# A change to a kernel

A Trainium2 kernel in raw Bass. Each change is traced through the code before it is run; then its result is given, and at the end why.

## The inputs

From the reference program:

~~~python
D_MODEL = 1024
BATCH = 1
SEQ = 512
DEPTH = 2
N_MIX_HEADS = 16
HEAD_DIM = D_MODEL // N_MIX_HEADS
N_HEADS_DIL = 6
DILATED_PAIRS = ((128, 1), (512, 4), (2048, 16))
N_HEADS_DIFF = 4
DIFF_QK_DIM = HEAD_DIM // 2
N_HEADS_SB = 6
D_MIX = (N_HEADS_DIL + N_HEADS_DIFF + N_HEADS_SB) * HEAD_DIM
IN_SIZES = (N_HEADS_DIL * HEAD_DIM,) * 3 + (N_HEADS_DIFF * 2 * DIFF_QK_DIM,) * 2 + (N_HEADS_DIFF * HEAD_DIM,) + (N_HEADS_SB * HEAD_DIM,) * 3
D_IN = sum(IN_SIZES)
D_FF = 2816
Q_BLOCK = 128
NORM_EPS = 1e-6
N_NORMS = 6
D_MIX_2 = D_MODEL
HG_WIDTH = D_MIX_2 // 2
HG_HEAD_DIM = 128
HG_HEADS = HG_WIDTH // HG_HEAD_DIM
HG_CHUNK = 64
NSA_WIDTH = D_MIX_2 - HG_WIDTH
NSA_HEAD_DIM = 64
NSA_HEADS = NSA_WIDTH // NSA_HEAD_DIM
NSA_KV_GROUPS = 2
NSA_HPG = NSA_HEADS // NSA_KV_GROUPS
CMP_BLOCK = 32
CMP_STRIDE = 16
CMP_HIDDEN = 128
SLC_BLOCK = 64
SLC_TOPK = 16
SLC_LOCAL = 2
WINDOW = 512
Q_BLOCK_2 = 64
N_BUCKETS = 32
MAX_DISTANCE = 128
ALPHA = (2.0 * DEPTH) ** 0.25
def setup_inputs(seed=0):
    out = dict(first_inputs(seed))
    for name, value in second_inputs(seed + 1).items():
        if name != "x":
            out[name + "_2"] = value
    return out
def setup_inputs(seed=0):
    import zlib
    import numpy as np
    out = dict(_drawn_inputs(seed))
    spreads = {}
    factors = {'diff_subln_gain': 3.321,
     'hg_lb_param_2': 4.544,
     'hg_norm_w_2': 8.0,
     'cmp_pos_k_2': 64.0,
     'cmp_pos_v_2': 47.011,
     'rel_bias_2': 8.0}
    for name, (base, spread) in spreads.items():
        noise = np.random.default_rng([zlib.crc32(name.encode()), seed]).standard_normal(out[name].shape)
        drawn = base * np.exp(spread * noise) if base else spread * noise
        out[name] = __import__('jax').numpy.asarray(drawn.astype(out[name].dtype))
    for name, factor in factors.items():
        out[name] = (out[name] * factor).astype(out[name].dtype)
    return out
~~~

## The kernel

This version passes the check below. Parts that the changes do not touch are left out, as marked.

~~~python
from contextlib import ExitStack
import math
import numpy as np
import concourse.bass as bass
from concourse import mybir
F32 = mybir.dt.float32
F32R = mybir.dt.float32r
BF16 = mybir.dt.bfloat16
ALU = mybir.AluOpType
ACT = mybir.ActivationFunctionType
AX_X = mybir.AxisListType.X
P = 128
S = 512
NT = S // P
D = 1024
KD = D // P
FF = 2816
KF = FF // P
DEPTH = 2
# ... lines 20 to 26 left out
EPS_LN = 1e-5
ALPHA = (2.0 * DEPTH) ** 0.25
DIL, DIFF, SB = 6, 4, 6
DH = 64
# ... lines 31 to 33 left out
HG = 4
NSA = 8
# ... lines 36 to 50 left out
def build(nc, t):
    ctx = ExitStack()
    with ctx:
        bank = [ctx.enter_context(nc.psum_tensor(f"bank{i}", [P, 512], F32)) for i in range(8)]
# ... lines 55 to 59 left out
        xT = at("xT", 0, [P, KD, S])
        yT = at("yT", 4096, [P, KD, S])
        hH = at("hH", 8192, [P, KD, S], F32R)
        hL = at("hL", 12288, [P, KD, S], F32R)
# ... lines 64 to 70 left out
        M = 27136
        guH = at("guH", M, [P, KF, S], F32R)
# ... lines 73 to 75 left out
        gfull = at("gfull", M + 2 * KF * S, [P, 2, S])
        MW = ((nc.sbuf_usable_end - base) // 4 - M - S) // 16 * 16
# ... lines 78 to 80 left out
        acc = at("acc", M + MW, [P, S])[:, :]
# ... lines 82 to 84 left out
        def sem(name):
            nsem[name] = ctx.enter_context(nc.semaphore(name))
            return nsem[name]
# ... lines 88 to 90 left out
        slots_done = sem("slots_done")
        xsq_ready = sem("xsq_ready")
        xsq_summed = sem("xsq_summed")
        acc_steps = sem("acc_steps")
        stat_ready = sem("stat_ready")
        g_scaled = sem("g_scaled")
        h_hi = sem("h_hi")
# ... lines 98 to 103 left out
        sq_ready = sem("sq_ready")
        sq_used = sem("sq_used")
        ln_ready = sem("ln_ready")
        rs_ready = sem("rs_ready")
        t_ready = sem("t_ready")
        x_ready = sem("x_ready")
        h_ready = sem("h_ready")
# ... lines 111 to 134 left out
        z_cum = sem("z_cum")
        z_parts = sem("z_parts")
        z_w = sem("z_w")
        z_pv = sem("z_pv")
        d_sq = sem("d_sq")
        d_sum = sem("d_sum")
        d_rs = sem("d_rs")
# ... lines 142 to 147 stand in the diff
        c_act = sem("c_act")
        c_out = sem("c_out")
        c_done = sem("c_done")
        c_norm = sem("c_norm")
        c_zero = sem("c_zero")
        c_half = sem("c_half")
        c_turn = sem("c_turn")
# ... lines 155 to 180 left out
        sq = sc.take(2 * S).rearrange("p (b s) -> p b s", b=2)
        lnv = sc.take(S)
        rs = sc.take(S)
        tmp = sc.take(2 * S).rearrange("p (b s) -> p b s", b=2)
# ... lines 185 to 188 left out
        onesD, blk64, negL, ident, negones = (mats[:, i, :] for i in (MEAN, HEAD_MEAN, NEG_FROM, IDENT, NEG1))
        def slot_sem(eng, n, i=0, per=0):
            eng.wait_ge(slot_in[n % NSLOT], i * (16 * per // NSLOT) + 16 * (n // NSLOT + 1))
        def landed(eng, n, i=0, per=0):
            eng.wait_ge(w_lo, i * per + (n + 1))
        spares = set()
        def parts_of(n, per=0):
# ... lines 196 to 198 left out
        def product(eng, out, n, c0, c1, hi, lo, first, last, per=0):
# ... lines 200 to 203 left out
        def load(eng, n, src, width, i=0, per=0):
# ... lines 205 to 207 left out
        def stream(eng, layer, arr, first, count, n0, width):
# ... lines 209 to 211 left out
            if loops:
                with eng.Fori(0, loops) as i:
# ... lines 214 to 223 left out
        def hi(eng, n, width=WIDE, i=0, per=0):
# ... lines 225 to 227 left out
            if per or (n >= NSLOT and n not in spares):
                eng.wait_ge(slots_done, i * per + (n - NSLOT + 1))
            eng.activation(parts_of(n, per)[0][:, 0:width], ring[:, n % NSLOT, 0:width], ACT.Copy).then_inc(w_hi, 1)
        def lo(eng, n, width=WIDE, i=0, per=0):
# ... lines 232 to 235 left out
            eng.tensor_tensor(l[:, 0:width], ring[:, n % NSLOT, 0:width], h[:, 0:width],
                              ALU.subtract).then_inc(w_lo, 1)
# ... lines 238 to 244 left out
        def add_squares(eng, r, m, i=0, per=0):
            eng.wait_ge(sq_ready, i * per + (8 * r + m + 1))
            if m == 0:
                eng.tensor_copy(acc, sq[:, 0, :]).then_inc(sq_used, 1)
                return
            if m == KD - 1:
                eng.wait_ge(stat_ready, 2 * r + 2)
                eng.sem_inc(sq_used, 1)
                return
            eng.wait_ge(sq_used, i * per + (8 * r + m + 2))
            eng.tensor_tensor(acc, acc, sq[:, m % 2, :], ALU.add).then_inc(sq_used, 1)
        def sum_x_squares(eng, p):
            eng.wait_ge(xsq_ready, 8 * p + 8)
            eng.tensor_reduce(acc, yT[:, :, :].rearrange("p c s -> p s c"), AX_X, ALU.add).then_inc(xsq_summed, 1)
        def pe_stat_out(eng, r):
            eng.wait_ge(sq_used, 8 * r + 7 + 2)
            eng.matmul(bank[6][:, :], onesD, acc, start=True, stop=False, skip_group_check=True)
            eng.wait_ge(sq_ready, 8 * r + 8)
            eng.matmul(bank[6][:, :], onesD, sq[:, 1, :], start=False, stop=True,
                       skip_group_check=True).then_inc(stat_ready, 1)
        def pe_stat_in(eng, p, columns=False):
            eng.wait_ge(xsq_summed, p + 1)
            if columns:
                for tile in range(NT):
                    eng.matmul(bank[7][:, tile:tile + 1], acc[:, tile * P:(tile + 1) * P],
                               onesD[:, 0:1], start=True, stop=True, skip_group_check=True)
            eng.matmul(bank[6][:, :], onesD, acc, start=True, stop=True).then_inc(stat_ready, 1)
        def act_root(eng, q, eps, on=6):
            if on == 6:
                eng.wait_ge(stat_ready, q + 1)
            else:
                eng.wait_ge(sq_used, 8 * q + 8 + 2)
            eng.activation(lnv, bank[on][:, :], ACT.Ln, bias=eps).then_inc(ln_ready, 1)
            eng.wait_ge(ln_ready, q + 1)
            eng.activation(rs, lnv, ACT.Exp, scale=-0.5).then_inc(rs_ready, 1)
        def act_split(eng, xr, gains, squares):
            for m in range(KD):
                if xr is None:
                    eng.wait_ge(x_in[m // 2], 16 if m // 2 else 32)
                else:
                    eng.wait_ge(x_ready, xr + m + 1)
                if gains is None:
                    eng.activation(hH[:, m, :], xT[:, m, :], ACT.Copy).then_inc(h_hi, 1)
                else:
                    eng.activation(hH[:, m, :], xT[:, m, :], ACT.Copy, scale=gains[:, m:m + 1]).then_inc(h_hi, 1)
                if squares:
                    eng.activation(yT[:, m, :], xT[:, m, :], ACT.Square).then_inc(xsq_ready, 1)
        def rest(eng, h0, m, gains):
            eng.wait_ge(h_hi, h0 + m + 1)
            if gains is None:
                eng.tensor_tensor(hL[:, m, :], xT[:, m, :], hH[:, m, :], ALU.subtract).then_inc(h_ready, 1)
            else:
                eng.scalar_tensor_tensor(hL[:, m, :], xT[:, m, :], gains[:, m:m + 1], hH[:, m, :],
                                         ALU.mult, ALU.subtract).then_inc(h_ready, 1)
        def scaled(eng, n, m, g):
            if n + m >= 2:
                eng.wait_ge(x_ready, n + m - 1)
            eng.scalar_tensor_tensor(tmp[:, m % 2, :], yT[:, m, :], g[:, m:m + 1], rs,
                                     ALU.mult, ALU.mult).then_inc(t_ready, 1)
        def moved(eng, n, m, b):
            eng.wait_ge(t_ready, n + m + 1)
            if b is None:
                eng.tensor_tensor(xT[:, m, :], xT[:, m, :], tmp[:, m % 2, :], ALU.add).then_inc(x_ready, 1)
            else:
                eng.tensor_scalar(xT[:, m, :], tmp[:, m % 2, :], b[:, m:m + 1], None, ALU.add).then_inc(x_ready, 1)
        def dve_post(eng, q, n, g, h0=None, gains=None, b=None):
            eng.wait_ge(rs_ready, q + 1)
            scaled(eng, n, 0, g)
            for m in range(KD + 1):
                if m < KD:
                    moved(eng, n, m, b)
                if m + 1 < KD:
                    scaled(eng, n, m + 1, g)
                if m >= 1 and h0 is not None:
                    rest(eng, h0, m - 1, gains)
        def pair_of(eng, n, h0, banks=(0, 2)):
            landed(eng, n + 1)
            for kc in range(KD):
                eng.wait_ge(h_ready, h0 + kc + 1)
                for u, out in enumerate(bank[b][:, :] for b in banks):
                    mm = product(eng, out, n + u, kc * P, (kc + 1) * P, hH[:, kc, :], hL[:, kc, :],
# ... lines 326 to 332 stand in the diff
                for kc in range(KD):
                    mm = product(eng, bank[k + 2 * u][:, :], n, kc * P, (kc + 1) * P,
                                 hH[:, kc, :], hL[:, kc, :], kc == 0, kc == KD - 1, per)
                mm.then_inc(slots_done, 1)
            if n0:
                eng.wait_ge(g_free, KF * c + 1)
                pair_of(eng, n0, h0)
            eng.wait_ge(g_free, KF * c + 2)
            slot(0, 1, 0)
            if stat is not None:
                pe_stat_in(eng, stat)
            slot(0, 1, 1)
            with eng.Fori(1, KF // 2) as i:
                for k in range(2):
                    eng.wait_ge(g_free, i * 2 + (KF * c + k + 1))
                    for u in range(2):
                        slot(i, k, u, 4)
            n1 = n0 + 2 * KF
# ... lines 351 to 360 stand in the diff
                                     guH[:, kc, :], guL[:, kc, :], kc == 0, kc == KF - 1)
                        kc += 1
# ... lines 363 to 371 stand in the diff
                    eng.wait_ge(sq_ready, i * per + (8 * q + m - 1))
                    eng.wait_ge(y_done, i * per + (8 * q + m + 1))
            return wait
        def ln_free(q):
            def wait(eng, m, i=0, per=0):
                eng.wait_ge(y_done, i * per + (8 * q + m + 1))
            return wait
        def act_y(eng, r, n1, per_tile, m, i=0, per=0):
            eng.wait_ge(slots_done, i * (per * per_tile) + (n1 + per_tile * (m + 1)))
            eng.wait_ge(sq_used, i * per + (8 * r + m + 1))
            eng.activation(sq[:, m % 2, :], bank[4 + m % 2][:, :], ACT.Square).then_inc(sq_ready, 1)
        def dve_y(eng, r, m, i=0, per=0):
            add_squares(eng, r, m, i, per)
            dst = yT[:, m, :] if per == 0 else yT[:, bass.ds(i * per + m, 1), :].rearrange("p a s -> p (a s)")
            eng.tensor_copy(dst, bank[4 + m % 2][:, :]).then_inc(y_done, 1)
        def dve_ys(eng, r):
            dve_y(eng, r, 0)
            with eng.Fori(0, 3) as i:
# ... lines 390 to 392 left out
        def act_silu(eng, c, n0, stat=None):
            def silu(k, i=0):
                if stat is None:
                    eng.wait_ge(g_free, i * 2 + (KF * c + k + 1))
                    eng.wait_ge(slots_done, i * 4 + (n0 + 2 * k + 1))
                    src = bank[k][:, :]
                else:
                    eng.wait_ge(g_scaled, i * 2 + (KF * c + k + 1))
                    src = tmp[:, k, :]
                eng.activation(tmp[:, k, :], src, ACT.Silu).then_inc(silu_ready, 1)
# ... lines 403 to 405 left out
            if stat is not None:
                act_root(eng, stat, EPS_RMS)
# ... lines 408 to 411 left out
            with eng.Fori(1, KF // 2) as i:
                for k in range(2):
                    silu(k, i)
                    hi(eng, n0 + 2 * k + 2, WIDE, i, 4)
                    hi(eng, n0 + 2 * k + 3, WIDE, i, 4)
            eng.preload_act_table_set(EXP_LN)
        def pool_silu(eng, n0):
            for k in range(0 if n0 else 1, 4):
                lo(eng, n0 + 2 + k)
# ... lines 421 to 427 stand in the diff
                        hi(eng, n1 + 3 * m + s + 2, WIDE, i, 3 * per)
                    take(m, i, per)
            with eng.Fori(0, KD // 2 - 1) as i:
                pair(i, 2)
# ... lines 432 to 437 stand in the diff
                for s in range(6):
                    lo(eng, n1 + s + 2, WIDE, i, 6)
            for s in range(6):
                lo(eng, n1 + 3 * (KD - 2) + s + 2, WIDE)
        def act_ffn(eng, c, r, n0, q):
            act_silu(eng, c, n0, q)
            act_down(eng, n0 + 2 * KF, lambda m, i, per: act_y(eng, r, n0 + 2 * KF, 3, m, i, per))
            act_root(eng, q + 1, EPS_RMS)
        def pool_ffn(eng, n0):
            pool_silu(eng, n0)
            pool_down(eng, n0 + 2 * KF)
        def dve_ffn(eng, c, n0, scaled):
            steps = 3 if scaled else 2
            with eng.Fori(0, KF // 2) as i:
                for k in range(2):
                    g = steps * (KF * c + k)
                    full, up = gfull[:, k, :], bank[2 + k][:, :]
                    at_h, at_l = (v[:, bass.ds(i * 2 + k, 1), :].rearrange("p a s -> p (a s)") for v in (guH, guL))
                    if scaled:
                        eng.wait_ge(slots_done, i * 4 + (n0 + 2 * k + 1))
                        eng.tensor_tensor(tmp[:, k, :], bank[k][:, :], rs, ALU.mult).then_inc(g_scaled, 1)
                    eng.wait_ge(slots_done, i * 4 + (n0 + 2 * k + 2))
                    if scaled:
                        eng.tensor_tensor(full, up, rs, ALU.mult).then_inc(gsteps, 1)
# ... lines 462 to 464 left out
                    eng.wait_ge(silu_ready, i * 2 + (KF * c + k + 1))
                    eng.tensor_tensor(full, tmp[:, k, :], up, ALU.mult).then_inc(gsteps, 1)
# ... lines 467 to 469 left out
                    eng.tensor_tensor(at_l, full, at_h, ALU.subtract).then_inc(g_free, 1)
# ... lines 471 to 475 left out
        def pe_proj_T(eng, n0, a, z, banks, h0=None, stat=None):
            j = a
            if h0 is not None:
                pair_of(eng, n0, h0, banks[0:2])
                j = a + 2
            for j in range(j, z):
# ... lines 482 to 485 left out
                for kc in range(KD):
                    mm = product(eng, bank[banks[j % len(banks)]][:, :], n, kc * P, (kc + 1) * P,
                                 hH[:, kc, :], hL[:, kc, :], kc == 0, kc == KD - 1)
                mm.then_inc(slots_done, 1)
                if stat is not None and j == 2:
                    pe_stat_in(eng, stat, columns=True)
# ... lines 492 to 495 left out
        def dve_proj_T(eng, j):
            eng.wait_ge(slots_done, (n_in + j if j < T_FIRST else late_slot(j - T_FIRST)) + 1)
            p = T_ORDER[j]
            eng.scalar_tensor_tensor(projT[:, p, :], bank[j % 3 if j < T_FIRST else 6][:, :], T_SCALES[p], rs,
                                     ALU.mult, ALU.mult).then_inc(tp_free, 1)
        def pe_late(eng, half):
# ... lines 502 to 508 left out
            if part:
                mm.then_inc(slots_done, 1)
# ... lines 511 to 520 left out
        def pe_proj_N(eng, n0, banks, w=512, per=(2, 2, 2, 2), taken=None):
            kc = 0
            for s, count in enumerate(per):
# ... lines 524 to 536 left out
                mm.then_inc(slots_done, 1)
        def dve_proj_N(eng, n0, banks, dst, w=512, slots=4, scale=None):
            eng.wait_ge(slots_done, n0 + slots)
            for b in range(NT):
                if scale is None:
                    eng.tensor_copy(dst[:, b, :], bank[banks[b]][:, 0:w]).then_inc(vp_free, 1)
                else:
                    eng.tensor_scalar(dst[:, b, :], bank[banks[b]][:, 0:w], scale[:, b:b + 1], None,
                                      ALU.mult).then_inc(vp_free, 1)
# ... lines 546 to 549 left out
        PR = 12
        prob = [sc.take(S) for _ in range(4)]
        probT = sc.take(4 * S * 2).rearrange("p (b j s) -> p b j s", b=2, j=NT)
        stat = sc.take(64)
# ... lines 554 to 634 left out
        def dve_soft(eng):
# ... lines 636 to 664 left out
            for u in range(len(units) + LAG + 2):
# ... lines 666 to 669 left out
                if u < len(units):
                    pair, i = units[u]
                    w = (i + 1) * P
                    for k in range(first_map[u], len(maps)):
# ... lines 674 to 679 left out
                        eng.tensor_tensor_reduce(prob[k % PR][:, 0:w], bank[k % 4][:, 0:w],
                                                 tab1[:, 2 * pair + g, S - w:S], 1.0, 3.0e38, ALU.add, ALU.min,
                                                 stat[:, k % PR:k % PR + 1]).then_inc(p_max, 1)
                if 1 <= u <= len(units):
                    post(u - 1)
        def act_soft(eng):
            def back(u):
                pair, i = units[u]
                for g in range(2):
# ... lines 689 to 691 left out
                    eng.activation(probT[:, g, 0:i + 1, i * P:(i + 1) * P],
                                   bank[TURNED[g]][:, 0:(i + 1) * P].rearrange("p (j s) -> p j s", j=i + 1),
                                   ACT.Copy).then_inc(p_back, 1)
            def take(pair):
                eng.wait_ge(o_ready, pair + 1)
                b = bank[HEADS_OUT][:, :]
                if pair < DIL // 2:
                    eng.activation(OUT_H[pair], b, ACT.Copy).then_inc(o_hi, 1)
                else:
                    if pair > DIL // 2:
                        eng.wait_ge(d_sum, pair - DIL // 2)
                    eng.activation(dsq, b, ACT.Square).then_inc(d_sq, 1)
            def root(n):
# ... lines 705 to 707 left out
                eng.activation(lnv, bank[3 + 3 * n][:, :], ACT.Ln, bias=EPS_RMS).then_inc(d_rs, 1)
                eng.wait_ge(d_rs, 2 * n + 1)
                eng.activation(lnv, lnv, ACT.Exp, scale=-0.5).then_inc(d_rs, 1)
            for u in range(len(units) + LAG + 1):
                if u < len(units):
                    w = (units[u][1] + 1) * P
                    for k in range(first_map[u], len(maps)):
# ... lines 715 to 717 left out
                        eng.activation(prob[k % PR][:, 0:w], prob[k % PR][:, 0:w], ACT.Exp, scale=-1.0,
                                       bias=stat[:, k % PR:k % PR + 1],
                                       accum_out=stat[:, 16 + k % PR:17 + k % PR]).then_inc(p_exp, 1)
# ... lines 721 to 729 left out
        def pool_diff(eng):
            for n in range(2):
# ... lines 732 to 735 left out
                eng.tensor_tensor(OUT_L[m], dfull[:, n, :], OUT_H[m], ALU.subtract).then_inc(d_out, 1)
# ... lines 737 to 741 left out
        def pe_stick(eng):
            def z(h):
# ... lines 744 to 746 left out
                for a in (0, 1, 3, 2):
                    c0, c1 = zcols(a, a * P, S)
                    eng.matmul(zb(h, a)[:, c0:c1], projT[lo:lo + DH, kk, a * P:(a + 1) * P],
                               projT[lo:lo + DH, q, a * P:S], start=(a != 3), stop=False,
                               skip_group_check=True)
# ... lines 752 to 785 left out
        def dve_stick(eng):
            def take(pair):
                eng.wait_ge(o_hi, DIL // 2 + pair + 1)
                eng.tensor_tensor(OUT_L[5 + pair], bank[7][:, :], OUT_H[5 + pair],
                                  ALU.subtract).then_inc(o_taken, 1)
            def softplus(h, a):
                c0, c1 = zcols(a, a * P, S)
                sp = softp[:, h % 2, triangle(a):triangle(a) + c1 - c0]
                eng.scalar_tensor_tensor(sp, zb(h, a)[:, c0:c1], 0.0, sp, ALU.max, ALU.add).then_inc(z_sp, 1)
            for h in range(SB):
# ... lines 796 to 800 left out
                for n, b in enumerate(Z_ORDER):
                    if n + 1 < NT:
                        softplus(h, Z_ORDER[n + 1])
                    sp, high, low = (v[:, h % 2, triangle(b):triangle(b) + (NT - b) * P] for v in (softp, spH, spL))
# ... lines 805 to 807 left out
                    eng.tensor_tensor(low, sp, high, ALU.subtract).then_inc(z_parts, 1)
# ... lines 809 to 811 left out
        def act_stick(eng):
            def first(h):
# ... lines 814 to 821 left out
                eng.activation(absz, absz, ACT.Exp, scale=-1.0).then_inc(z_exp, 1)
# ... lines 823 to 825 left out
                eng.activation(softp[:, h % 2, :], absz, ACT.Ln, bias=1.0).then_inc(z_ln, 1)
            def weights(h):
# ... lines 828 to 830 left out
                for a in range(NT):
                    c0, c1 = zcols(a, a * P, S)
                    t0 = triangle(a)
                    eng.activation(wts[:, h % 2, t0:t0 + c1 - c0], zb(h, a)[:, c0:c1], ACT.Exp).then_inc(z_w, 1)
            def take(pair):
                eng.wait_ge(z_pv, 2 * pair + 2)
                eng.activation(OUT_H[5 + pair], bank[7][:, :], ACT.Copy).then_inc(o_hi, 1)
            first(0)
            for h in range(SB):
                if h + 1 < SB:
                    first(h + 1)
                weights(h)
# ... lines 843 to 853 stand in the diff
                                 parts_h[kc], parts_l[kc], kc == 0, kc == KD - 1)
                mm.then_inc(slots_done, 1)
            for m in range(KD):
                col(m)
        found = {"slot_in0": 32, "slot_in1": 32, "w_hi": 3, "w_lo": 3, "slots_done": 2, "h_hi": KD, "h_ready": KD,
                 "xsq_ready": KD, "g_free": 2, "sq_used": 2, "y_done": 2}
        def start_layer(block):
            names = sorted(nsem, key=lambda name: nsem[name].num)
            cuts = [0] + [names.index([n for n in names if n in found][k]) for k in (3, 6, 9)] + [len(names)]
# ... lines 863 to 886 left out
        spares.add(2)
        with nc.Block() as block:
            @block.sync
            def _(sp):
# ... lines 891 to 895 left out
                for m in range(4):
                    sp.dma_start(xT[:, 2 * m:2 * m + 2, :], t["xT"][:, 2 * m:2 * m + 2, :]).then_inc(x_in[m], 16)
# ... lines 898 to 908 left out
                sp.dma_start(t["bias"], biases).then_inc(bias_out, 16)
# ... lines 910 to 949 left out
        A, B = 2 * KF, 3 * KD
# ... lines 951 to 958 left out
        with nc.Fori(0, DEPTH) as layer:
            with nc.Block() as block:
                @block.sync
                def _(sp):
# ... lines 963 to 969 left out
                    sp.wait_ge(slots_done, n_in)
# ... lines 971 to 993 left out
                def _(act):
# ... lines 995 to 999 left out
                    act.activation(rlog, bank[7][:, 0:NT], ACT.Ln, bias=EPS_RMS).then_inc(r_steps, 1)
                    act.wait_ge(r_steps, 1)
                    act.activation(rcol, rlog, ACT.Exp, scale=-0.5).then_inc(r_steps, 1)
                    act_hi(act, n_in + 4, T_FIRST + 6)
                    act.wait_ge(seq, 4)
                    act.activation(lamtmp[:, 2:4], lamtmp[:, 0:2], ACT.Exp).then_inc(par_ready, 1)
# ... lines 1006 to 1064 left out
        HQ, HGT, NQ, KCM, VCM, KSL, KWI = 0, 4, 8, 12, 13, 14, 15
# ... lines 1066 to 1078 left out
        g1, b1, g2, b2 = (small[:, 8 * n:8 * n + 8] for n in range(4))
# ... lines 1080 to 1218 left out
        def act_turn(eng, j):
            eng.wait_ge(slots_done, n_in2 + T2_SLOT[j] + 1)
            p = T2_ORDER[j]
            eng.activation(projT[:, p, :], bank[turn_bank(j)][:, :], ACT.Copy,
                           scale=-DH ** -0.5 if NQ <= p < NQ + 4 else 1.0).then_inc(tp_free, 1)
        def pe_turn(eng, j, kcs=range(KD)):
# ... lines 1225 to 1263 left out
        def pe_hgrn(eng):
# ... lines 1265 to 1275 left out
            def scores(u):
# ... lines 1277 to 1284 left out
                eng.matmul(bank[3][:, 3 * P:4 * P], kT[:, h, b * P:(b + 1) * P],
                           projT[:, HQ + h, b * P:(b + 1) * P], start=True, stop=True,
                           skip_group_check=True).then_inc(a_ready, 1)
# ... lines 1288 to 1304 left out
            def output(u):
# ... lines 1306 to 1312 left out
                if b:
                    n = 3 * h + b - 1
                    eng.wait_ge(st_ready, n + 1)
                    mm = eng.matmul(o, ST[:, n % 4, :], QI[:, u % 4, :], start=False, stop=True,
                                    skip_group_check=True)
# ... lines 1318 to 1452 left out
        least, sums, recip = ([st3[:, 6 * (3 * k + r):6 * (3 * k + r) + 6] for r in range(3)] for k in range(3))
        pT = [probS.rearrange("p (w j s) -> p w j s", w=2, j=NT), yflat.rearrange("p (w j s) -> p w j s", w=2, j=NT)]
        NU = 4 * NT
        CMP, SLC, WIN = range(3)
        MADE = ((CMP, 0), (SLC, 1), (CMP, 1), (SLC, 0), (WIN, 1), (WIN, 0))
        READ = ((SLC, 1), (CMP, 0), (CMP, 1), (SLC, 0), (WIN, 1), (WIN, 0))
# ... lines 1459 to 1470 left out
        def pe_nsa(eng):
# ... lines 1472 to 1502 left out
            def pv(hp):
# ... lines 1504 to 1506 left out
                for w in range(2):
                    for j in range(NT):
                        for g in range(2):
                            lo = g * DH
                            eng.matmul(o[lo:lo + DH, j * P:S], vg[:, j, w * P + lo:w * P + lo + DH],
                                       pT[g][:, w, j, j * P:S], start=(w == 0 and j == 0), stop=False,
                                       skip_group_check=True)
# ... lines 1514 to 1535 left out
        def dve_gates(eng):
            eng.wait_ge(gate_ready, 1)
            g2d = gate.rearrange("p b n -> p (b n)")
            eng.tensor_scalar(g2d, g2d, 1.0, None, ALU.add).then_inc(p_rec, 1)
# ... lines 1540 to 1542 left out
            eng.tensor_scalar(gate[:, 0, 0:8], gate[:, 0, 0:8], valid, None, ALU.mult).then_inc(p_rec, 1)
            eng.wait_ge(p_rec, 3)
        def dve_nsa(eng):
# ... lines 1546 to 1548 left out
            def post(u):
# ... lines 1550 to 1552 left out
                eng.reciprocal(recip[r], sums[r]).then_inc(p_rec, 1)
                eng.wait_ge(p_rec, 2 * u + 4)
                eng.tensor_tensor(recip[r].rearrange("p (g w) -> p g w", g=2), recip[r].rearrange("p (g w) -> p g w", g=2),
                                  gate[:, i, :].rearrange("p (w g h) -> p g w h", w=3, g=2)[:, :, :, hp],
                                  ALU.mult).then_inc(p_rec, 1)
# ... lines 1558 to 1560 left out
                eng.tensor_tensor(both, both, recip[r].rearrange("p (g w) -> p g w", g=2)[:, :, 0:1]
                                  .broadcast_to([P, 2, cw(i)]), ALU.mult).then_inc(c_norm, 1)
                for w in (SLC, WIN):
                    for g in range(2):
                        mine = pslot[r][:, w - 1, g, 0:n]
                        eng.tensor_scalar(mine, mine, recip[r][:, 3 * g + w:3 * g + w + 1], None,
                                          ALU.mult).then_inc(p_norm, 1)
# ... lines 1568 to 1572 left out
            def take(hp):
                eng.wait_ge(o_hi, hp + 1)
                eng.tensor_tensor(hL[:, HG + hp, :], bank[7][:, :], hH[:, HG + hp, :], ALU.subtract).then_inc(o_taken, 1)
            for u in range(NU + 2):
                if u < NU:
# ... lines 1578 to 1580 left out
                    for o, (w, g) in enumerate(READ):
                        h = hp + 4 * g
                        m = cw(i) if w == CMP else n
                        bias = tab2[:, h, c0:c0 + 16 * (m - 1) + 1:16] if w == CMP else tab2[:, h, S - n:S]
# ... lines 1585 to 1591 left out
                        eng.tensor_tensor_reduce(out, score_bank(w, g, m), bias, 1.0, 3.0e38,
                                                 ALU.add, ALU.min, least[r][:, 3 * g + w:3 * g + w + 1]).then_inc(p_max, 1)
# ... lines 1594 to 1600 left out
        def act_nsa(eng):
            def back(u):
                hp, i = divmod(u, NT)
                for w in range(2):
                    for g in range(2):
# ... lines 1606 to 1608 left out
                        eng.activation(pT[g][:, w, 0:i + 1, i * P:(i + 1) * P],
                                       bank[5 + g][:, 0:(i + 1) * P].rearrange("p (j s) -> p j s", j=i + 1),
                                       ACT.Copy).then_inc(p_back, 1)
            def take(hp):
                eng.wait_ge(o_ready, hp + 1)
                eng.activation(hH[:, HG + hp, :], bank[7][:, :], ACT.Copy).then_inc(o_hi, 1)
            for u in range(NU + 2):
                if u < NU:
                    i, r = u % NT, u % 3
                    for o, (w, g) in enumerate(READ):
# ... lines 1619 to 1622 left out
                        eng.activation(p, p, ACT.Exp, scale=-1.0, bias=least[r][:, k:k + 1],
                                       accum_out=sums[r][:, k:k + 1]).then_inc(p_exp, 1)
                if u >= 5 and (u - 1) % NT == 0:
                    take((u - 1) // NT - 1)
                if 1 <= u <= NU:
                    back(u - 1)
        def dve_sum(eng, q, n1, per_tile, m, i=0, per=0):
            eng.wait_ge(slots_done, i * (per * per_tile) + (n1 + per_tile * (m + 1)))
            if per == 0:
                x, y = xT[:, m, :], yT[:, m, :]
# ... lines 1633 to 1664 stand in the diff
        n_next2 = n_ffn2 + FFN_SLOTS
        total_slots[0] = n_next2 + 3
        spares.clear()
        spares.update((2, n_ffn2 + 2, n_next2 + 2))
        widths += [WIDE] * n_vg + [c * VG for c in VG_ROWS]
        with nc.Fori(0, DEPTH) as layer:
            with nc.Block() as block:
                @block.sync
                def _(sp):
# ... lines 1674 to 1690 left out
                    sp.dma_start(tab2, t["bias"]).then_inc(tab_in, 16)
                    stream(sp, layer, t["w8_2"], 26, KD - 2 + A, n_out2 + 2, WIDE)
                    stream_down(sp, layer, t["down_2"], 0, n_ffn2 + A)
# ... lines 1694 to 1696 left out
                def _(pe):
# ... lines 1698 to 1708 left out
                    pe.wait_ge(k_back, HG)
                    pe_proj_N(pe, n_in2 + 14, (1, 3, 4, 5))
                    pe.wait_ge(tp_free, T2_EARLY)
                    pe.wait_ge(suf_exp, 3)
                    pe_proj_N(pe, n_vg, (6, 7, 0, 2), VG, VG_ROWS)
                    pe.wait_ge(vp_free, 12)
                    pe_hgrn(pe)
                    pe_nsa(pe)
# ... lines 1717 to 1725 stand in the diff
                def _(act):
                    for j in range(3):
                        act_turn(act, j)
                        if j:
                            hi(act, n_in2 + j + 2)
                    act.preload_act_table_set(EXP_LN)
                    for n in range(3):
# ... lines 1733 to 1745 left out
                    act_hgrn_suffix(act)
                    act.wait_ge(tp_free, T2_EARLY)
                    for h in range(HG):
                        act.activation(projT[:, HGT + h, :], projT[:, HGT + h, :], ACT.Silu).then_inc(silu_g, 1)
                    act.preload_act_table_set(EXP_LN)
                    act_hi(act, n_in2 + 16, 8)
                    act.wait_ge(vp_free, 12)
# ... lines 1753 to 1766 stand in the diff
                    dve.wait_ge(par_in, 80)
                    dve_windows(dve, 0)
                    dve_forget(dve)
                    dve_proj_N(dve, n_in2 + 3, (1, 3, 4, 5), LF)
                    dve_forget_gates(dve)
                    dve_compress(dve)
                    dve_forget_last(dve)
                    dve_hgrn_keys(dve)
                    dve_proj_N(dve, n_in2 + 14, (1, 3, 4, 5), HV)
                    dve_proj_N(dve, n_vg, (6, 7, 0, 2), vg, VG, len(VG_ROWS))
                    dve_gates(dve)
# ... lines 1778 to 1797 stand in the diff
                    pool_hgrn(pool)
                    los(pool, n_out2 + 2, n_ffn2 + 2)
                    pool_ffn(pool, n_ffn2)
                    lo(pool, n_next2 + 2)
            with nc.Block() as block:
                start_layer(block)
        with nc.Block() as block:
            @block.sync
            def _(sp):
                sp.dma_start(t["out"], xT[:, :, :]).then_inc(io, 16)
# ... lines 1808 to 1810 left out
def constants():
# ... lines 1812 to 1815 left out
    mult = np.where((dist >= 0) & (count > 0), count, 1)
    dil = [np.where((dist >= 0) & (count > 0), sl * dist - np.log(mult), BIG) for sl in alibi(DIL)]
# ... lines 1818 to 1842 left out
def down(w):
    return np.concatenate([parts(w[:, m * P:(m + 1) * P].reshape(KF, P, P), DOWN, P) for m in range(KD)])
def gate_up(g, u):
    return np.stack([columns(g), columns(u)], 1).reshape(2 * KF, P, WIDE)
def by_partition(v):
    return v.reshape(-1, KD, P).transpose(2, 0, 1).reshape(P, -1)
def laid_out(x, norm_gains, w_ffn_gate, w_ffn_up, w_ffn_down, w_in, w_out, diff_lambda, diff_subln_gain, **second):
    a = {}
    a["xT"] = x[0].T.reshape(KD, P, S).transpose(1, 0, 2)
    a["table1"], a["mats"] = constants()
    w8, w11 = [], []
    for l in range(DEPTH):
# ... lines 1855 to 1861 left out
        w11 += [down(w_ffn_down[l, 0]), down(w_ffn_down[l, 1])]
# ... lines 1863 to 1902 left out
def laid_out_2(a, w_in_2, hg_lb_param_2, hg_norm_w_2, cmp_pos_k_2, cmp_w1_k_2, cmp_w2_k_2, cmp_pos_v_2,
# ... lines 1904 to 1913 left out
    for l in range(DEPTH):
        c = np.cumsum([0, 512, 512, 512, 512, 512] + [128] * 6 + [24])
        hq, hf, hi, hg, nq, kc, vc, ks, vs, kw, vw, gt = (w_in_2[l][:, c[i]:c[i + 1]] for i in range(12))
# ... lines 1917 to 1934 left out
def kernel(**inputs):
# ... lines 1936 to 1942 left out
    t["bias"] = nc.dram_tensor("bias", (P, NSA, S), F32).ap()
# ... lines 1944 to 1948 left out
~~~

## The check

Each version is built for the chip and then run in the instruction-level simulator with its race detector on. The run must end, and the outputs must be finite and agree with the reference within bounds. A version can fail by a data race, a semaphore race, a deadlock, NaN or inf, wrong values, a read of memory that it has not written, or a refusal by the build. The simulator fills memory that was never written with NaN and refuses most reads of bytes that still belong to an earlier tile.

## Change 1, to the kernel above

~~~diff
--- before.py
+++ after.py
@@ -142,6 +142,16 @@
         d_out = sem("d_out")
         y_done = sem("y_done")
         c_ready = sem("c_ready")
+        x_scaled = sem("x_scaled")
+        shift_ready = sem("shift_ready")
+        c_sq = sem("c_sq")
+        c_sum = sem("c_sum")
+        d_part = sem("d_part")
+        e_ready = sem("e_ready")
+        e_sq = sem("e_sq")
+        v_ready = sem("v_ready")
+        var_ready = sem("var_ready")
+        sub_ready = sem("sub_ready")
         w_in1 = sem("w_in1")
         win = sem("win")
         c_hid = sem("c_hid")
@@ -326,7 +336,7 @@
                                  kc == 0, kc == KD - 1)
                     if kc == KD - 1:
                         mm.then_inc(slots_done, 1)
-        def pe_ffn(eng, c, n0, h0, free, stat=None):
+        def pe_ffn(eng, c, n0, h0, free, stat=None, norm=None):
             def slot(i, k, u, per=0):
                 n = n0 + 2 * k + u
                 landed(eng, n, i, 4)
@@ -351,10 +361,15 @@
             def down(m, i=0, per=0, first=False):
                 free(eng, m, i, per)
                 kc = 0
+                within = () if norm is None else pe_within(norm)
                 for s, tiles_ in enumerate(DOWN):
                     n = n1 + 3 * m + s
                     landed(eng, n, i, 3 * per)
                     for b in range(tiles_):
+                        if within and (m, kc) == (6, 6):
+                            within[0](eng)
+                        if within and (m, kc) == (7, KF - 2):
+                            within[1](eng)
                         if first and kc in (0, KF - 2, KF - 1):
                             eng.wait_ge(g_free, KF * (c + 1) + 2 - (2, 1, 0)[(0, KF - 2, KF - 1).index(kc)])
                         mm = product(eng, bank[4 + m % 2][:, :], n, b * P, (b + 1) * P,
@@ -363,9 +378,12 @@
                     mm.then_inc(slots_done, 1)
             down(0, first=True)
             down(1)
-            with eng.Fori(0, 3) as i:
+            with eng.Fori(0, 3 if norm is None else 2) as i:
                 down(2, i, 2)
                 down(3, i, 2)
+            if norm is not None:
+                down(6)
+                down(7)
         def rms_free(q):
             def wait(eng, m, i=0, per=0):
                 if 8 * q + m >= 2:
@@ -421,7 +439,10 @@
             with eng.Fori(1, KF // 2) as i:
                 for k in range(4):
                     lo(eng, n0 + 2 + k, WIDE, i, 4)
-        def act_down(eng, n1, take):
+        def act_squares(eng, m, s):
+            for k in {(6, 0): (0, 1, 2), (6, 1): (3, 4, 5), (7, 0): (6,)}.get((m, s), ()):
+                act_square(eng, 1, k)
+        def act_down(eng, n1, take, within=None):
             def pair(i, per):
                 for m in range(2):
                     for s in range(3):
@@ -432,6 +453,8 @@
             for m in (KD - 2, KD - 1):
                 for s in range(3):
                     hi(eng, n1 + 3 * m + s + 2, WIDE)
+                    if within is not None:
+                        within(eng, m, s)
                 take(m, 0, 0)
         def pool_down(eng, n1):
             with eng.Fori(0, KD // 2 - 1) as i:
@@ -843,11 +866,15 @@
                 if h >= 2 and h % 2 == 0:
                     take(h // 2 - 1)
             take(2)
-        def pe_out(eng, n0, free, made, parts_h, parts_l):
+        def pe_out(eng, n0, free, made, parts_h, parts_l, norm=None):
             def col(m):
                 free(eng, m)
                 landed(eng, n0 + m)
                 for kc in range(KD):
+                    if norm is not None and (m, kc) == (4, 4):
+                        pe_within(norm)[0](eng)
+                    if norm is not None and (m, kc) == (KD - 1, KD - 1):
+                        pe_within(norm)[1](eng)
                     if m == 0 and made[kc]:
                         eng.wait_ge(*made[kc])
                     mm = product(eng, bank[4 + m % 2][:, :], n0 + m, kc * P, (kc + 1) * P,
@@ -1633,32 +1660,126 @@
             else:
                 x, y = (v[:, bass.ds(i * per + m, 1), :].rearrange("p a s -> p (a s)") for v in (xT, yT))
             eng.scalar_tensor_tensor(y, x, ALPHA, bank[4 + m % 2][:, :], ALU.mult, ALU.add).then_inc(y_done, 1)
+        SHIFTED = (4, 6)
+        ADDED = (0, SHIFTED[0])
+        SQ_BANK = (1, 3)
+        sqsum = tmp[:, 1, :]
         def add_output(eng, q, m, i=0, per=0):
             eng.wait_ge(y_done, i * per + (8 * q + m + 3))
             if m == 0:
                 eng.tensor_copy(acc, yT[:, 0, :]).then_inc(acc_steps, 1)
                 return
             y = yT[:, m, :] if per == 0 else yT[:, bass.ds(i * per + m, 1), :].rearrange("p a s -> p (a s)")
-            eng.wait_ge(acc_steps, i * per + (8 * q + m))
+            eng.wait_ge(acc_steps, i * per + (ADDED[q] + m))
             eng.tensor_tensor(acc, acc, y, ALU.add).then_inc(acc_steps, 1)
+        def pe_within(q):
+            def shift(eng):
+                eng.wait_ge(acc_steps, ADDED[q] + SHIFTED[q])
+                eng.matmul(bank[6][:, :], onesD, acc, start=True, stop=True,
+                           skip_group_check=True).then_inc(shift_ready, 1)
+            def sums(eng):
+                eng.wait_ge(c_ready, 8 * q + 8)
+                if q == 0:
+                    eng.wait_ge(d_part, 2)
+                eng.matmul(bank[6][:, :], onesD, acc if q == 0 else yT[:, KD - 2, :], start=True, stop=False,
+                           skip_group_check=True)
+                eng.wait_ge(c_sum, 7 * q + 7)
+                eng.matmul(bank[7][:, :], onesD, sqsum, start=True, stop=False, skip_group_check=True)
+            return shift, sums
         def pe_layer_norm(eng, q):
-            eng.wait_ge(acc_steps, 8 * q + 8)
-            eng.matmul(bank[6][:, :], onesD, acc, start=True, stop=True).then_inc(stat_ready, 1)
+            eng.wait_ge(y_done, 8 * q + 8 + 2)
+            eng.matmul(bank[6][:, :], onesD, yT[:, KD - 1, :], start=False, stop=True,
+                       skip_group_check=True).then_inc(e_ready, 1)
+            eng.wait_ge(c_sq, 8 * q + 8)
+            eng.matmul(bank[7][:, :], onesD, sq[:, 0, :], start=False, stop=True,
+                       skip_group_check=True).then_inc(v_ready, 1)
+        def center(eng, q, m):
+            eng.wait_ge(shift_ready, q + 1)
+            if m == KD - 1:
+                eng.wait_ge(x_scaled, q + 1)
+            else:
+                eng.wait_ge(y_done, 8 * q + m + 3)
+            eng.scalar_tensor_tensor(yT[:, m, :], bank[6][:, :], -KD / SHIFTED[q], yT[:, m, :],
+                                     ALU.mult, ALU.add).then_inc(c_ready, 1)
+        CENTERED = [(0, 1, 2, 3, 7, 4, 5, 6), (0, 1, 2, 3, 4, 5, 7, 6)]
+        def centered(q, m):
+            return 8 * q + CENTERED[q].index(m) + 1
+        def add_square(eng, q, m):
+            eng.wait_ge(c_sq, 8 * q + m + 1)
+            if m == 0:
+                eng.tensor_copy(sqsum, bank[SQ_BANK[0]][:, :]).then_inc(c_sum, 1)
+                return
+            eng.wait_ge(c_sum, 7 * q + m)
+            eng.tensor_tensor(sqsum, bank[SQ_BANK[m % 2]][:, :], sqsum, ALU.add).then_inc(c_sum, 1)
+        def dve_ln(eng, q, g, b, h0, n1, per_tile):
+            n = SHIFTED[q]
+            for m in CENTERED[q][:n + 1]:
+                center(eng, q, m)
+            for m in range(n, KD - 1):
+                dve_sum(eng, q, n1, per_tile, m)
+                center(eng, q, m)
+                if q == 0 and m == n + 1:
+                    eng.wait_ge(c_ready, centered(q, m))
+                    eng.tensor_tensor(acc, yT[:, n, :], yT[:, m, :], ALU.add).then_inc(d_part, 1)
+                if q == 0 and m == n + 2:
+                    eng.wait_ge(c_ready, centered(q, m))
+                    eng.wait_ge(d_part, 1)
+                    eng.tensor_tensor(acc, acc, yT[:, m, :], ALU.add).then_inc(d_part, 1)
+                for k in ((0, 1, 2), (3, 4), (5, 6))[m - n] if q == 0 else range(KD - 1):
+                    add_square(eng, q, k)
+            eng.wait_ge(slots_done, n1 + per_tile * KD)
+            eng.wait_ge(c_ready, 8 * q + 8)
+            eng.tensor_tensor(yT[:, KD - 1, :], bank[5][:, :], yT[:, KD - 1, :], ALU.add).then_inc(y_done, 1)
+            def sub(m):
+                if m == KD - 1:
+                    eng.wait_ge(y_done, 8 * q + 8 + 2)
+                eng.tensor_tensor(yT[:, m, :], yT[:, m, :], bank[6][:, :], ALU.subtract).then_inc(sub_ready, 1)
+            def scale(m):
+                eng.wait_ge(sub_ready, 8 * q + m + 1)
+                eng.scalar_tensor_tensor(yT[:, m, :], yT[:, m, :], g[:, m:m + 1], rs,
+                                         ALU.mult, ALU.mult).then_inc(t_ready, 1)
+            def low(m):
+                eng.wait_ge(h_hi, h0 + m + 1)
+                eng.scalar_tensor_tensor(hL[:, m, :], yT[:, m, :], b[:, m:m + 1], hH[:, m, :],
+                                         ALU.add, ALU.subtract).then_inc(h_ready, 1)
+            eng.wait_ge(e_ready, q + 1)
+            sub(0)
+            sub(1)
+            eng.wait_ge(e_sq, q + 1)
+            eng.wait_ge(v_ready, q + 1)
+            eng.tensor_tensor(rs, bank[7][:, :], lnv, ALU.subtract).then_inc(var_ready, 1)
+            sub(2)
+            sub(3)
+            eng.wait_ge(rs_ready, q + 1)
+            scale(0)
             for m in range(KD):
-                eng.wait_ge(sq_ready, 8 * q + m + 1)
-                eng.matmul(bank[7][:, :], onesD, sq[:, m % 2, :], start=(m == 0), stop=(m == KD - 1),
-                           skip_group_check=True).then_inc(sq_used, 1)
-        def dve_ln(eng, q, g, b, h0):
-            eng.wait_ge(stat_ready, q + 1)
-            for m in range(KD):
-                eng.tensor_tensor(yT[:, m, :], yT[:, m, :], bank[6][:, :], ALU.subtract).then_inc(c_ready, 1)
-            dve_post(eng, q, 8 * q, g, h0, b=b)
-        def act_ln(eng, q):
-            for m in range(KD):
-                eng.wait_ge(c_ready, 8 * q + m + 1)
-                eng.wait_ge(sq_used, 8 * q + m + 1)
-                eng.activation(sq[:, m % 2, :], yT[:, m, :], ACT.Square).then_inc(sq_ready, 1)
-            act_root(eng, q, EPS_LN, 7)
+                if m + 4 < KD:
+                    sub(m + 4)
+                if m + 1 < KD:
+                    scale(m + 1)
+                low(m)
+        def act_square(eng, q, m):
+            eng.wait_ge(c_ready, centered(q, m))
+            if m >= 2:
+                eng.wait_ge(c_sum, 7 * q + m - 1)
+            eng.activation(bank[SQ_BANK[m % 2]][:, :], yT[:, m, :], ACT.Square).then_inc(c_sq, 1)
+        def act_x_scaled(eng):
+            eng.activation(yT[:, KD - 1, :], xT[:, KD - 1, :], ACT.Copy, scale=ALPHA).then_inc(x_scaled, 1)
+        def act_ln(eng, q, b):
+            eng.wait_ge(y_done, 8 * q + 8 + 2)
+            eng.activation(sq[:, 0, :], yT[:, KD - 1, :], ACT.Square).then_inc(c_sq, 1)
+            eng.wait_ge(e_ready, q + 1)
+            eng.activation(lnv, bank[6][:, :], ACT.Square).then_inc(e_sq, 1)
+            eng.wait_ge(var_ready, q + 1)
+            eng.activation(lnv, rs, ACT.Ln, bias=EPS_LN).then_inc(ln_ready, 1)
+            eng.wait_ge(ln_ready, q + 1)
+            eng.activation(rs, lnv, ACT.Exp, scale=-0.5).then_inc(rs_ready, 1)
+            for m in range(KD + 1):
+                if m < KD:
+                    eng.wait_ge(t_ready, 8 * q + m + 1)
+                    eng.activation(hH[:, m, :], yT[:, m, :], ACT.Identity, bias=b[:, m:m + 1]).then_inc(h_hi, 1)
+                if m:
+                    eng.activation(xT[:, m - 1, :], yT[:, m - 1, :], ACT.Identity, bias=b[:, m - 1:m]).then_inc(x_ready, 1)
         n_in2, n_vg = 0, 18
         n_out2 = 28
         n_ffn2 = n_out2 + KD
@@ -1717,9 +1838,9 @@
                     pe_out(pe, n_out2, ln_free(0), [(hmix, 12), None, None, None]
                            + [(o_taken, 1 + pair) for pair in range(4)],
                            [guH[:, HQ + h, :] for h in range(HG)] + [hH[:, kc, :] for kc in range(HG, KD)],
-                           [guH[:, HGT + h, :] for h in range(HG)] + [hL[:, kc, :] for kc in range(HG, KD)])
+                           [guH[:, HGT + h, :] for h in range(HG)] + [hL[:, kc, :] for kc in range(HG, KD)], norm=0)
                     pe_layer_norm(pe, 0)
-                    pe_ffn(pe, 0, n_ffn2, 8, ln_free(1))
+                    pe_ffn(pe, 0, n_ffn2, 8, ln_free(1), norm=1)
                     pe_layer_norm(pe, 1)
                     pair_of(pe, n_next2, 16)
                 @block.scalar
@@ -1753,14 +1874,16 @@
                     act.activation(gate, vg[:, :, 256:280], ACT.Exp, scale=-1.0).then_inc(gate_ready, 1)
                     act_hgrn(act)
                     act_nsa(act)
+                    act_x_scaled(act)
                     for m in range(KD):
                         hi(act, n_out2 + m + 2)
-                    act_ln(act, 0)
-                    act_split(act, 0, None, False)
+                        for k in ((), (), (), (0, 1, 2, 3), (4,), (5,), (6,), ())[m]:
+                            act_square(act, 0, k)
+                    act_ln(act, 0, b1)
                     act_silu(act, 0, n_ffn2)
-                    act_down(act, n_ffn2 + A, lambda m, i, per: None)
-                    act_ln(act, 1)
-                    act_split(act, 8, None, False)
+                    act_x_scaled(act)
+                    act_down(act, n_ffn2 + A, lambda m, i, per: None, act_squares)
+                    act_ln(act, 1, b2)
                     hi(act, n_next2 + 2)
                 @block.vector
                 def _(dve):
@@ -1778,20 +1901,20 @@
                     dve.wait_ge(span_in, 16)
                     dve_hgrn(dve)
                     dve_nsa(dve)
-                    for m in range(KD):
+                    for m in range(SHIFTED[0]):
                         dve_sum(dve, 0, n_out2, 1, m)
                         add_output(dve, 0, m)
-                    dve_ln(dve, 0, g1, b1, 8)
+                    dve_ln(dve, 0, g1, b1, 8, n_out2, 1)
                     dve_ffn(dve, 0, n_ffn2, False)
                     dve_sum(dve, 1, n_ffn2 + A, 3, 0)
                     add_output(dve, 1, 0)
-                    with dve.Fori(0, 3) as i:
+                    with dve.Fori(0, 2) as i:
                         for m in (1, 2):
                             dve_sum(dve, 1, n_ffn2 + A, 3, m, i, 2)
                             add_output(dve, 1, m, i, 2)
-                    dve_sum(dve, 1, n_ffn2 + A, 3, KD - 1)
-                    add_output(dve, 1, KD - 1)
-                    dve_ln(dve, 1, g2, b2, 16)
+                    dve_sum(dve, 1, n_ffn2 + A, 3, SHIFTED[1] - 1)
+                    add_output(dve, 1, SHIFTED[1] - 1)
+                    dve_ln(dve, 1, g2, b2, 16, n_ffn2 + A, 3)
                 @block.gpsimd
                 def _(pool):
                     los(pool, 3, n_in2 + 24)
~~~

### Trace

1. Hunks in order.
- Ten new semaphores.
- `pe_ffn` gets `norm`: `pe_within` calls at (m,kc) = (6,6) and (7,20), a rolled loop of 2 trips, then static columns 6 and 7.
- `act_squares`, and a `within` hook in `act_down`.
- `pe_out` gets calls at (4,4) and (7,7).
- The layer norm is rewritten over yT, acc, tmp[:,1], sq[:,0], lnv, rs and banks 1, 3, 6, 7.
- The PE, ACT and DVE streams of the second loop call the new forms.

2. Arithmetic. For q=0 acc holds y0..y3 and bank 6 holds onesD times acc, that is sum/1024. `-KD / SHIFTED[q]` = -2 gives the mean of 512 rows. For q=1 it is -8/6 over 768 rows. The first n centred chunks then sum to zero, so the remaining mean needs only chunks 4..7 (q=0: acc = 4+5+6, plus yT[7]) or 6 and 7 (q=1: `yT[:, KD - 2, :]`, plus yT[7]). Variance is bank 7 minus lnv, E[d²]-e². yT[7] begins as ALPHA*x7, is centred, then gains bank 5. The formula is right.

3. Counts. y_done starts at 2; `dve_sum(m)` leaves 8q+m+3, and the last add leaves 8q+10, as waited for. acc_steps: q=0 ends at 4; q=1 m=0 makes 5, m=1 waits 4+1, rolled trip i=1 m=2 waits 2+6=8, m=5 waits 9 and makes 10, which is `ADDED[q] + SHIFTED[q]`. c_ready: orders 0,1,2,3,7,4,5,6 and 0..5,7,6 match `CENTERED[q][:n + 1]` plus the tail. c_sum makes 7 per norm, c_sq 8. sub_ready and t_ready make 8 each, in m order. Each of these has one incrementing engine. All agree.

4. Does q=0 deadlock? PE at column 4, kc 4 waits acc_steps 4, which DVE reaches from columns 0..3. ACT does squares 0..3 after `hi` with m=3. Square 2 needs c_sum 1, and DVE adds square 0 after dve_sum(4), so column 4 must finish. Its weights were split earlier, and column 5's were split by the `hi` just before these squares. Squares 4, 5, 6 need centres 6, 7, 8 and c_sum 3, 4, 5, supplied by DVE groups (0,1,2) and (3,4). The `hi` with m=6 (n_ffn2) needs an earlier slot free. NSLOT is not printed; the two slot_in names suggest 2, giving a need for column 6 done, not column 7. PE in column 7 waits c_sum 7, which follows square 6. `hi` with m=7 comes after that. No cycle.

5. Does q=1 deadlock? ACT does squares 0,1,2 after `hi(n1+20)`. Square 2 needs c_sum 8, and DVE adds only after `dve_sum(dve, 1, ..., 6)`, so all of column 6 must finish. Its last slot is n1+20, already split; the low half is Pool's. It finishes. Then n1+21 and squares 3..5, n1+22, n1+23 once n1+21 is consumed, and square 6. PE at kc=20 is in the last slot, n1+23, already split before square 6. The c_sum 14 wait is met. No cycle.

6. PSUM reuse. Shift writes bank 6; eight centres read it; `sums` waits c_ready 8q+8 before overwriting it. Banks 6 and 7 keep open groups while products go to banks 4 and 5; the Trainium skill (PSUM) clears written bits only for the bank written, so the groups stay intact. Banks 1 and 3: square m waits c_sum 7q+m-1, so the add of m-2 has read that bank. Later PE writes into banks 1 and 3 follow `pair_of`, whose h_ready comes after every add. At q=1 the FFN's readers of these banks precede DVE's centring, which ACT waits on. Bank 7's earlier NSA readers are covered by o_taken, bank 6's by the chain to column completion.

7. Scratch hazards. NSA's pT[1] is yflat, 4096 elements, so yT[7] lies in it if the name is what it says. `act_x_scaled` comes after `act_nsa`, whose last trip, u=17, takes pair 3 after o_ready 4. That covers PE's last printed pT reads. The second acc build waits on shift_ready inside `center` first, and its two steps chain through d_part. sqsum is tmp[:,1]; the next ACT write there is silu, behind PE's later slots_done. PE's read of acc is complete before q=1 overwrites it.

8. xT is now written by ACT and read by DVE at `dve_sum(dve, 1, ...)` with no x_ready wait. Is it ordered? ACT's silu_ready increments follow those writes on a strict FIFO queue, and DVE waits on silu_ready throughout `dve_ffn`. ACT's own later read of xT[7] follows silu waits on g_free 3 and up, which DVE reaches only after silu_ready. Its overwrite of yT[7] follows slots_done from PE, which used h_ready 16, after `low(7)`. Closed, provided ACT completes in issue order.

9. The closing chain. ACT's e² read waits e_ready; DVE waits e_sq and v_ready, writes rs, ACT waits var_ready, writes lnv, ln_ready, rs. Sub(7) waits y_done, and ACT's square of yT[7] precedes e_sq, which DVE waited for before sub(2). PE's use of yT[7] precedes e_ready. `low` waits h_hi, behind t_ready. Counts start from h_hi = 8, matching h0 8 and 16. b1 and b2 reach ACT after DVE's par_in wait through later chains.

10. One uncovered pair: `sub(0)` and `sub(1)` on DVE read bank 6 after e_ready, and ACT's `eng.activation(lnv, bank[6][:, :], ACT.Square)` waits on that same e_ready. Nothing orders the two reads. The Trainium skill on PSUM says ScalarE-read with VectorE-read of one bank and quadrant raises a collision on the chip. The bytes are only read, so an ordinary race detector has no conflicting write; whether this simulator counts two reads as a bank conflict cannot be read from the page.

11. Legality. `add_square` and `center` take one PSUM input each; Square writes fp32 into PSUM; no Pool or DMA touches PSUM. `pe_within` and `act_square` are closures resolved at call time, and the first loop passes no norm. The semaphore total is hidden, though ten more is modest.

12. Weighing. Counts, cycles, reuse and arithmetic close. The sole real suspicion is the read-against-read on bank 6, a possible bank conflict only if the detector models it. The riskiest access otherwise is PE's overwrite of bank 6 in `sums`, closed by `eng.wait_ge(c_ready, 8 * q + 8)`. The forecast is a pass, with B as the main alternative.

Verdict before the run: it passes the check (chance of passing: 75 in 100).

### Result

The version failed with a data race.

~~~text
PsumBankConflict: PSUM bank conflict (core 0): Activation READ(bank6) and the earlier DVE READ(bank6) both use PSUM bank 6, partitions 0-31, and nothing orders them: the earlier instruction is DVE instruction #1788 and engine Activation is only synchronized with DVE instructions through #1786.
Prior Instruction I-9964 : DVE TensorTensor out=[dt.float32@yT_50_set+512:[[4096, 128], [1, 512]]] in=[dt.float32@yT_50_set+512:[[4096, 128], [1, 512]], dt.float32@bank6_set:[[512, 128], [1, 512]]] op=AluOpType.subtract  update:S[sub_ready]++1
Current Instruction I-8918 : ACT Activation wait:S[e_ready]>=1 out=[dt.float32@work_56_set+1024:[[3072, 128], [1, 512]]] in=[dt.float32@bank6_set:[[512, 128], [1, 512]], 0, 1, 0] func=ActivationFunctionType.Square  update:S[e_sq]++1
  F
~~~

## Trying a fix

Step 10 found this fault. In the message, DVE #1788 is `sub(1)`, by its `yT` offset 512; #1786 is the `y_done` add. ACT's `lnv` Square waits only on `e_ready`. Every bank 6 subtraction must follow that read, so `e_sq` must precede `sub(0)`.

~~~diff
--- before.py
+++ after.py
@@ -1744,7 +1744,7 @@
                                          ALU.add, ALU.subtract).then_inc(h_ready, 1)
             eng.wait_ge(e_ready, q + 1)
+            eng.wait_ge(e_sq, q + 1)
             sub(0)
             sub(1)
-            eng.wait_ge(e_sq, q + 1)
             eng.wait_ge(v_ready, q + 1)
             eng.tensor_tensor(rs, bank[7][:, :], lnv, ALU.subtract).then_inc(var_ready, 1)
~~~

`e_sq` now orders ACT's bank 6 read before all eight subtractions at both norms. ACT's path to `e_sq` needs only `y_done` and `e_ready`, both reached before DVE's new waiting point, so no cycle appears. No count or allocation changes. The centring reads already precede `e_ready` through `c_ready` and `sums`. The remaining risk is a later fault that the first stop hid, mainly in the left-out parts or in the reuse of `xT` and banks 1 and 3. Chance of passing: 85 in 100.

The patched version passed the check.

The run confirms that waiting on `e_sq` before `sub(0)` removes the reported conflict and that no further fault stops the simulated check; the patched version was not run on a chip. The patch cures the fault and gives up the overlap of `sub(0)` and `sub(1)` with ACT's Square. "Every bank 6 subtraction must follow that read" is too strong: either order would do, and `sub(2)` onward already followed it.

## Why change 1 failed

Two engines may not use one PSUM bank and quadrant at once, two reads included; the rule is in the message and in the Trainium skill on PSUM. In the kernel before change 1 only DVE read bank 6 in this norm, since ACT's root read bank 7.

A run on a chip could fail too: ScalarE-read against VectorE-read of one bank and quadrant has been measured to raise `PSUM_COLLISION`, and colliding readers mostly get wrong data.

The trace in hindsight. Step 10 found the exact pair and the rule, then discounted it: "an ordinary race detector has no conflicting write". That assumed a detector that looks at bytes only. The printed check does not say whether its data races include two reads of one PSUM bank, but step 10 had itself stated that a read against a read collides. With that rule in hand, the two `eng.wait_ge(e_ready, q + 1)` lines, followed by bank 6 reads on different engines, were reason to forecast a data race rather than a pass.

Step 12 repeated the error by weighing the pair as "a possible bank conflict only if the detector models it" and forecasting a pass. Step 9 named the `e_sq` wait but did not ask which bank 6 reads stand before it.

The patched version passed with that wait moved and nothing else changed, so no second fault stopped the check.

To carry over. When a change lets a second engine read a PSUM bank, check that every access by the other engines to that bank and quadrant is ordered against it, reads included; one semaphore that releases both readers gives no order between them.
